# A change to a kernel

A Trainium2 kernel in raw Bass. Each change is traced through the code before it is run; then its result is given, and at the end why.

## The inputs

From the reference program:

~~~python
D_MODEL = 1024
BATCH = 1
SEQ = 512
DEPTH = 2
DEC_BATCH = 8
DEC_SEQ = 16
PAST_LEN = 256
CHUNK = 64
N_EVEN = (DEPTH + 1) // 2
N_ODD = DEPTH // 2
RMS_EPS = 1e-6
LN_EPS = 1e-5
CONF_DIM = 512
CONF_WIDTH = 31
SSD_HEADS = 8
SSD_HEAD_DIM = 64
SSD_DIM = SSD_HEADS * SSD_HEAD_DIM
SSD_STATE = 128
SSD_GROUPS = 2
SSD_CONV = 4
SSD_XBC = SSD_DIM + 2 * SSD_GROUPS * SSD_STATE
SSD_CHUNK = CHUNK
EV_PROJ = 2 * CONF_DIM + SSD_DIM + SSD_XBC + SSD_HEADS
EV_MIX = CONF_DIM + SSD_DIM
SC_DIM = 512
SC_WIDTH = 3
FOX_HEADS = 8
FOX_HEAD_DIM = 64
FOX_DIM = FOX_HEADS * FOX_HEAD_DIM
Q_BLOCK = 128
OD_PROJ = 3 * SC_DIM + 3 * FOX_DIM + FOX_HEADS
OD_MIX = SC_DIM + FOX_DIM
MEM_TOKENS = 256
MEM_HEADS = 4
MEM_HEAD_DIM = 128
MEM_DIM = MEM_HEADS * MEM_HEAD_DIM
FFN_DIM = -(-8 * D_MODEL // (3 * 256)) * 256
kernel_name = 'hybrid_stream_encoder_step'
~~~

The reference program's inputs, by name, type and shape:

~~~text
x_prompt: float32 [1, 512, 1024]
x_sample: float32 [8, 16, 1024]
state_conf_conv: float32 [1, 8, 30, 512]
state_ssd_conv: float32 [1, 8, 3, 1024]
state_ssd: float32 [1, 8, 8, 64, 128]
state_sconv: float32 [1, 8, 2, 512]
cache_fox_k: float32 [1, 8, 256, 8, 64]
cache_fox_v: float32 [1, 8, 256, 8, 64]
cache_fox_logf: float32 [1, 8, 256, 8]
cache_mem_k: float32 [2, 8, 256, 4, 128]
cache_mem_v: float32 [2, 8, 256, 4, 128]
mem_prompt: float32 [1, 256, 1024]
norm_mix_g: float32 [2, 1024]
norm_cross_g: float32 [2, 1024]
norm_mem_g: float32 [2, 1024]
norm_ffn_g: float32 [2, 1024]
ev_w_in: float32 [1, 1024, 2568]
ev_w_out: float32 [1, 1024, 1024]
conf_dw_w: float32 [1, 31, 512]
conf_dw_b: float32 [1, 512]
conf_ln_g: float32 [1, 512]
conf_ln_b: float32 [1, 512]
ssd_conv_w: float32 [1, 4, 1024]
ssd_conv_b: float32 [1, 1024]
ssd_dt_bias: float32 [1, 8]
ssd_a_log: float32 [1, 8]
ssd_d: float32 [1, 8]
ssd_norm_g: float32 [1, 512]
od_w_in: float32 [1, 1024, 3080]
od_w_out: float32 [1, 1024, 1024]
sconv_w: float32 [1, 3, 512]
fox_q_norm_g: float32 [1, 64]
fox_k_norm_g: float32 [1, 64]
fox_f_bias: float32 [1, 8]
xa_wq: float32 [2, 1024, 512]
xa_wk: float32 [2, 1024, 512]
xa_wv: float32 [2, 1024, 512]
xa_wo: float32 [2, 512, 1024]
xa_q_norm_g: float32 [2, 128]
xa_k_norm_g: float32 [2, 128]
ffn_w1: float32 [2, 1024, 2816]
ffn_w3: float32 [2, 1024, 2816]
ffn_w2: float32 [2, 2816, 1024]
~~~

## The kernel

This version passes the check below. Parts that the changes do not touch are left out, as marked.

~~~python
from contextlib import ExitStack
import numpy as np
import concourse.bass as bass
from concourse import mybir
F32 = mybir.dt.float32
F32R = mybir.dt.float32r
ALU = mybir.AluOpType
ACT = mybir.ActivationFunctionType
AX_X = mybir.AxisListType.X
P = 128
D = 1024
KD = D // P
SEQ, REQ, STEP = 512, 8, 16
NS = REQ * STEP
T = SEQ + NS
PAST = 256
HID = 2816
KH = HID // P
HALF = KH // 2
KS = 6
CONF, CW = 512, 31
XBC, XW = 1024, 4
SC, SW = 512, 3
NH = 8
HD = 64
MH, MT = 4, 256
CPROMPT, CREQ = CW - 1 + SEQ, CW - 1 + STEP
CONF_ROW = CPROMPT + REQ * CREQ
XPROMPT, XREQ = XW - 1 + SEQ, XW - 1 + STEP
XBC_ROW = XPROMPT + REQ * XREQ
SPROMPT, SREQ = SW - 1 + SEQ, SW - 1 + STEP
SC_ROW = SPROMPT + REQ * SREQ
NCH = T // P
NSEG = SEQ // P + REQ
KALL = PAST + STEP
NEG = -1e30
RING = 4
WCH = 2048
# ... lines 39 to 43 left out
for _n, _w in (("ident", P), ("ones", P), ("half", P), ("cmask", P), ("lmask", P), ("smask", P),
               ("d8", NH), ("sel", 4 * P), ("nd16", P), ("req", REQ), ("negwin", 240), ("r16", P), ("m16", STEP)):
    _place(CONST, _n, _w)
PAR = {}
for _n, _w in (("mix0", KD), ("mix1", KD), ("cross0", KD), ("cross1", KD), ("mem0", KD), ("mem1", KD),
               ("ffn0", KD), ("ffn1", KD), ("cw", 4 * CW), ("cb", 4), ("lng", 4), ("lnb", 4),
               ("xw", KD * XW), ("xb", KD), ("gn", 4), ("sw", 4 * SW), ("fq", 1), ("fk", 1),
               ("xq0", 1), ("xq1", 1), ("xk0", 1), ("xk1", 1), ("dskip", 4),
               ("dtb", 1), ("alog", 1), ("fb", 1), ("wdt", KD * NH), ("wf", KD * NH)):
    _place(PAR, _n, _w)
SCAN_TILES = 5 * (NCH - 1) + 4 + REQ
TILE = {}
# ... lines 56 to 62 stand in the diff
TILE0 = {k: v[0] for k, v in TILE.items() if k != "_"}
APPLIED, NORM, _a, _m = {}, [], 0, 0
for _n, _c in ([("mix0", 8), ("mem", 16)] + [(f"mk{l}.{j}", 0) for l in range(2) for j in range(4)]
               + [("mean", 4), ("var", 4), ("gn0", 2), ("gn1", 2), ("cross0", 8)]
               + [(f"q0.{j}", 1) for j in range(4)] + [("ffn0", 8), ("mix1", 8)]
# ... lines 68 to 70 left out
    APPLIED[_n] = _a
# ... lines 72 to 79 left out
CHUNKS, CHUNK, PIECE0 = [], {}, {"_": 0}
def _chunks(name, count, width, ends):
    CHUNK[name] = len(CHUNKS)
    CHUNKS.extend(("w_" + name, i, width, ends(i)) for i in range(count))
def _pairs(tile):
    return lambda i: TILE0[tile] + 2 * i + 2
def _cross_ffn(l):
    _chunks("q" + l, 2, WCH, _pairs("q" + l))
    _chunks("wo" + l, 4, 4 * 256, _pairs("wo" + l))
    for half in "ab":
        for name in ("up" + l + half, "down" + l + half):
            PIECE0[name] = PIECE0["_"]
            count, width = (HALF, WCH) if name[0] == "u" else (KD, HALF * P)
            PIECE0["_"] += 2 * count
            _chunks(name, count, width, lambda i: -(PIECE0[name] + 2 * i + 2))
_chunks("glu", 4, WCH, _pairs("glu"))
for _l in "01":
    _chunks("mk" + _l, 2, WCH, _pairs("mk" + _l))
    _chunks("mv" + _l, 2, WCH, lambda i, t="mv" + _l: TILE0[t] + 2)
_chunks("xbc", 4, WCH, _pairs("xbc"))
# ... lines 100 to 109 stand in the diff
NFOX = 4 * NH + REQ
NX = 10
SCALE_X = 128 ** -0.5
def build(nc, dram):
    ctx = ExitStack()
    with ctx:
        def sb(name, shape):
            return ctx.enter_context(nc.sbuf_tensor(name, shape, F32))
        def sem(name):
            return ctx.enter_context(nc.semaphore(name))
        const = sb("const", [P, CONST["_"]])
        par = sb("par", [P, PAR["_"]])
        def cst(name, rows=P):
            o, n = CONST[name]
            return const[0:rows, o:o + n]
        def pr(name, i=0, rows=P):
            o = PAR[name][0] + i
            return par[0:rows, o:o + 1]
# ... lines 128 to 132 left out
        tmp = work[:, 2:4, :]
        mkT = sb("mkT", [P, LAYERS, MH, MT])
        mv = sb("mv", [P, LAYERS, 2, 512])
        small = sb("small", [P, 8])
        stats = sb("stats", [P, 2, 8])
        csend = sb("csend", [NH, NSEG])
        cdiag = sb("cdiag", [NH, NSEG, NH])
# ... lines 140 to 148 stand in the diff
        assert 2 * KD * T + 2 * HALF * T + 4 * KD * P <= KD * T + ARENA
        class Region:
            def __init__(self, at=0):
                self.at = at
            def __call__(self, *shape, rows=P):
                n = int(np.prod(shape))
                v = arena[0:rows, self.at:self.at + n]
                self.at += n
                assert self.at <= ARENA, self.at
                names = "abcd"[:len(shape)]
                if len(shape) > 1:
                    v = v.rearrange(f"p ({' '.join(names)}) -> p {' '.join(names)}",
                                    **{c: s for c, s in zip(names[1:], shape[1:])})
                return v
# ... lines 163 to 180 left out
        Lm = r(NH, P)
        ysc = r(4, P)
        assert r.at <= scan_room
        r = Region(scan_room + 4 * T)
        Pm = r(NH, P)
# ... lines 186 to 207 stand in the diff
        xkc = r(4, 2, MH, MT)
        xvc = r(4, 2, 2, 512)
        xqb = r(REQ, 320)
        wf = work[:, :, :].rearrange("p a b -> p (a b)")
        fP = wf[:, 0:3 * 512].rearrange("p (b m) -> p b m", b=3)
# ... lines 213 to 215 left out
        G = [ctx.enter_context(nc.psum_tensor(f"G{i}", [P, 1024], F32)) for i in range(2)]
        S = ctx.enter_context(nc.psum_tensor("S", [P, 2, 512], F32))
        Q = ctx.enter_context(nc.psum_tensor("Q", [P, 2, 512], F32))
        QF = Q[:, :, :].rearrange("p a b -> p (a b)")
        HT = T // 2
# ... lines 221 to 226 stand in the diff
        chunk_in = [sem(f"chunk_in{i}") for i in range(RING)]
        tile_done = sem("tile_done")
        read = [sem(f"read{i}") for i in range(2)]
        S_done, Q_done = sem("S_done"), sem("Q_done")
        S_read = [sem(f"S_read{i}") for i in range(2)]
        Q_read = [sem(f"Q_read{i}") for i in range(2)]
        act_self, dve_self = sem("act_self"), sem("dve_self")
        sq_ready, sq_used = sem("sq_ready"), sem("sq_used")
        added = sem("added")
        stat_read, rstd_ready = sem("stat_read"), sem("rstd_ready")
        applied = sem("applied")
        mk_applied, pool_self = sem("mk_applied"), sem("pool_self")
        small_ready, outs = sem("small_ready"), sem("outs")
        conv, xconv, xbc_done = sem("conv"), sem("xconv"), sem("xbc_done")
        mixed = sem("mixed")
        dt_abs, dt_log, cs_ready, de_ready = map(sem, ("dt_abs", "dt_log", "cs_ready", "de_ready"))
        state_in, xdte_ready, gated, hT_zero = map(sem, ("state_in", "xdte_ready", "gated", "hT_zero"))
        fdif_ready = sem("fdif_ready")
        neg_ready, prob_ready, qblk_ready = map(sem, ("neg_ready", "prob_ready", "qblk_ready"))
        keys_in = [sem(f"keys_in{i}") for i in range(2)]
        values_in = [sem(f"values_in{i}") for i in range(2)]
        xcache_in = [sem(f"xcache_in{i}") for i in range(4)]
        sc_in, flog_in, f_abs, f_log, f_ready, fcum_ready, gbc = map(
            sem, ("sc_in", "flog_in", "f_abs", "f_log", "f_ready", "fcum_ready", "gbc"))
        block = ctx.enter_context(nc.Block())
        CONV_OUTS = 8 + 16
        SCAN_OUTS = CONV_OUTS + 2 + 2
        ODD_OUTS = SCAN_OUTS + 8 + 3
        def tile_wait(eng, n):
            eng.wait_ge(tile_done, n + 1)
        def read_wait(eng, n):
            eng.wait_ge(read[n % 2], n // 2 + 1)
        def padded(buf, j, pad, prompt, req, off):
            a = buf[:, j, off:off + SEQ]
            b = buf[:, j, prompt:prompt + REQ * req].rearrange("p (r t) -> p r t", r=REQ)
            return a, b[:, :, off:off + STEP]
# ... lines 263 to 275 stand in the diff
        def _(sp):
            sp.dma_start(const[:, :], dram["const"]).then_inc(const_in, 16)
            for k in range(0, KD, 2):
                sp.dma_start(x[:, k:k + 2, :], dram["x"][:, k:k + 2, :]).then_inc(x_in[k // 2], 16)
            sp.dma_start(par[:, :], dram["par"]).then_inc(par_in, 16)
            def load(c, idx, free):
                array, _, width, _ = CHUNKS[c]
                if free is not None:
                    done, count = free
                    sp.wait_ge(done, count)
                sp.dma_start(ring[:, c % RING, 0:width], dram[array][idx].rearrange("a p n -> (a p) n"))\
                    .then_inc(chunk_in[c % RING], 16)
            def slot_free(c):
                if c < RING:
                    return None
                count = CHUNKS[c - RING][3]
                return (tile_done, count) if count > 0 else (split, -count)
# ... lines 293 to 299 stand in the diff
                    loops = count // RING
                    with sp.Fori(1, loops) as i:
                        for u in range(RING):
                            load(c + u, bass.ds(i * RING + u, 1),
                                 (split, i * (2 * RING) + (PIECE0[name] + 2 * (u + 1 - RING))))
# ... lines 305 to 311 left out
        def _(pool):
            stores = [0]
            def store(dst, src):
                pool.dma_start(dst, src).then_inc(outs, 16)
                stores[0] += 1
            def stores_landed():
                pool.wait_ge(outs, 16 * stores[0])
# ... lines 319 to 353 left out
            read_wait(pool, TILE0["scan"] + 5 * (NCH - 1) - 1)
# ... lines 355 to 358 left out
            stores_landed()
            assert stores[0] == SCAN_OUTS
            def cross_caches(l, after):
                tile_wait(pool, after)
                for n in range(4):
# ... lines 364 to 373 stand in the diff
                    pool.wait_ge(S_done, 2 * NCH + NX + 4 * NH + rq - 1)
                pool.dma_start(kc[:, rq % 2], dram["fox_k"][rq]).then_inc(keys_in[rq % 2], 16)
            def fox_values(rq):
                if rq >= 2:
                    tile_wait(pool, TILE0["fo"] + 4 * NH + rq - 2)
                pool.dma_start(vc[:, rq % 2], dram["fox_v"][rq]).then_inc(values_in[rq % 2], 16)
            for rq in range(2):
                fox_keys(rq)
                fox_values(rq)
            pool.wait_ge(sc_in, 16 * 4)
            for j in range(4):
                read_wait(pool, TILE0["cgu"] + 2 * j + 1)
                store(dram["o_sc_p"][:, j], cgu[:, j, SEQ:SEQ + SW - 1])
                store(dram["o_sc_s"][:, j], cgu[:, j, SPROMPT:].rearrange(
                    "p (r t) -> p r t", r=REQ)[:, :, STEP:])
            pool.wait_ge(applied, APPLIED["fqk.7"])
            store(dram["o_fk"], fqk[:, 4:8, :])
            for c in range(NCH):
                read_wait(pool, TILE0["fv"] + c)
            store(dram["o_fv"], fv)
            pool.wait_ge(f_ready, 1)
            store(dram["o_fl"], fl)
# ... lines 396 to 409 left out
        def _(pe):
# ... lines 411 to 417 left out
            def begin(n, before=None):
                pe.wait_ge(read[n % 2], n // 2 if before is None else before)
                return G[n % 2]
            def project(n, wslot, col, KT, rhs, cols=256, width=T, normed=None):
                out = begin(n)
                wide = min(512, width)
                for k in range(KT):
                    if normed is not None:
                        pe.wait_ge(applied, normed + k)
                    w = ring[:, wslot, k * cols + col:k * cols + col + P]
                    first, last = k == 0, k == KT - 1
                    m = mm(out[:, 0:wide], w, rhs(k)[:, 0:wide], first, last)
# ... lines 430 to 436 stand in the diff
                pe.wait_ge(split, p + 1)
                for k in range(KT):
# ... lines 439 to 445 stand in the diff
                                   k == 0 and start == 0 and wpart + xpart == 0,
                                   stop and k == KT - 1 and wpart == 1)
                m.then_inc(tile_done if stop else half_used, 1)
            def rows(buf):
                return lambda k: buf[:, k, :]
            def stat(k, tiles, ones, width=T, src=None):
                if k == 0:
                    pe.wait_ge(stat_read, nstat[0])
                    for b in range(2):
                        pe.wait_ge(Q_read[b], nQ[b])
                    nstat[0] += 1
                if src is None:
                    pe.wait_ge(sq_ready, nready[0] + 1)
                    src = sq[:, nready[0] % 2, :]
                    nready[0] += 1
                wide = min(512, width)
                m = mm(QF[:, 0:wide], ones, src[:, 0:wide], k == 0, k == tiles - 1)
                if width > 512:
                    m = mm(QF[:, 512:width], ones, src[:, 512:width], k == 0, k == tiles - 1)
                m.then_inc(sq_used, 1)
# ... lines 466 to 473 left out
            def projections(name, tiles, KT, rhs, cols=256, after=None, norm=None):
                normed = APPLIED[norm] - KD + 1 if norm else None
                for n in range(tiles):
                    if n % 2 == 0:
                        s = chunk(CHUNK[name] + n // 2)
                    project(TILE0[name] + n, s, n % 2 * P, KT, rhs, cols=cols, normed=None if n else normed)
                    if after:
                        after(n)
            def residual_stat(norms):
                pe.wait_ge(added, SUM_ADDS * (norms + 1))
# ... lines 484 to 494 stand in the diff
                m.then_inc(tile_done, 1)
            def frame_major(n, lhs, sa, sc):
                out = begin(n)
                for k in range(KD):
# ... lines 499 to 502 left out
                m.then_inc(tile_done, 1)
            for k in range(KD):
                stat(k, KD, ones)
            projections("glu", 8, KD, rows(h), norm="mix0",
                        after=lambda n: n == 1 and [stat(k, KD, ones, MT) for k in range(KD)])
# ... lines 508 to 527 left out
            for v in range(2):
                for c in range(NCH):
                    at = (v * NCH + c) * NH
                    m = nc.tensor.transpose(out[:, at:at + NH], dtb[:, 1 + v, c * P:(c + 1) * P],
                                            ident[0:NH, 0:NH])
            m.then_inc(tile_done, 1)
# ... lines 534 to 541 left out
            for c in range(NCH):
# ... lines 543 to 583 left out
                if run:
                    pe.wait_ge(state_in, 16)
                    for rq in range(REQ):
                        for j in range(4):
                            at = SEQ + rq * STEP
# ... lines 589 to 611 left out
            def cross_and_ffn(l):
# ... lines 613 to 643 left out
                def values(it):
# ... lines 645 to 647 left out
                    for sl in range(2):
# ... lines 649 to 655 left out
                        for e in range(2):
                            for hh in range(MH):
                                at = e * 64 + hh * STEP
# ... lines 659 to 662 left out
                    m.then_inc(tile_done, 1)
# ... lines 664 to 674 left out
                for half in "ab":
                    t0, p0 = TILE0[f"up{l}{half}"], PIECE0[f"up{l}{half}"]
# ... lines 677 to 682 left out
                    t0, p0 = TILE0[f"down{l}{half}"], PIECE0[f"down{l}{half}"]
                    read_wait(pe, t0 - 2 * HALF + 2 * KS - 1)
                    def down(j, i=0, before=None):
                        n, p = t0 + j, i * 4 + (p0 + 2 * j)
                        split_product(n, 0, p, KS, gs, before=before, stop=False)
                        read_wait(pe, t0 - 1)
                        split_product(n, 1, p + 1, HALF - KS, gs, start=KS)
                    with pe.Fori(0, KD // 2) as i:
                        for j in range(2):
                            down(j, i, before=i + (t0 + j) // 2)
                if l == 0:
                    residual_stat(2)
            pe.wait_ge(mixed, 4)
# ... lines 696 to 712 stand in the diff
            def fox_scores(it):
                b = it % 2
                fill_S(b)
                if it < 4 * NH:
# ... lines 717 to 725 left out
                else:
                    rq = it - 4 * NH
                    old, new = S[:, b, 0:PAST], S[:, b, PAST:PAST + P]
                    pe.wait_ge(qblk_ready, 1 + rq + 1)
                    pe.wait_ge(keys_in[rq % 2], 16 * (rq // 2 + 1))
# ... lines 731 to 752 left out
            def fox_values(it):
# ... lines 754 to 763 left out
                else:
                    rq = it - 4 * NH
                    pe.wait_ge(values_in[rq % 2], 16 * (rq // 2 + 1))
# ... lines 767 to 771 left out
                m.then_inc(tile_done, 1)
            for it in range(NFOX + 3):
                if it < NFOX:
                    fox_scores(it)
                if 2 <= it <= NFOX + 1:
                    fox_transposes(it - 2)
                if it >= 3:
# ... lines 779 to 785 stand in the diff
            nsq, nsum, nstat, nself = [0], [0], [0], [0]
            def A(*a, **k):
                return nc.scalar.activation(*a, **k)
            def own(ins):
                ins.then_inc(act_self, 1)
                nself[0] += 1
                act.wait_ge(act_self, nself[0])
            def square(src, width=T):
                if nsq[0] >= 2:
                    act.wait_ge(sq_used, SUMMED[nsq[0] - 2])
                A(sq[:, nsq[0] % 2, 0:width], src, ACT.Square).then_inc(sq_ready, 1)
                nsq[0] += 1
            def sums(tiles):
# ... lines 799 to 801 left out
                if m >= 2:
                    by_pool, count = NORM[m - 2]
                    act.wait_ge(mk_applied if by_pool else applied, count)
                nstat[0] += 1
                return rstd[:, m % 2, :]
            def inv_std(tiles, scale, eps=0, width=T):
                r = sums(tiles)[:, 0:width]
                A(r, QF[:, 0:width], ACT.Ln, scale=scale, bias=small[:, eps:eps + 1]).then_inc(stat_read, 1)
                act.wait_ge(stat_read, nstat[0])
                A(r, r, ACT.Exp, scale=-0.5).then_inc(rstd_ready, 1)
# ... lines 812 to 823 stand in the diff
                        inv_std(1, scale, width=width)
                inv_std(1, scale, width=width)
            def high_part(name, u, s, done, count, i=0):
                c = CHUNK[name] + u
                if s == 0:
                    act.wait_ge(chunk_in[c % RING], i * 16 + 16 * (c // RING + 1))
                act.wait_ge(done, count)
                src, hi, _ = piece(name, u, s)
                A(hi, src, ACT.Copy).then_inc(high, 1)
            def residual_square(norms, n, j):
# ... lines 834 to 836 left out
                else:
                    act.wait_ge(added, SUM_ADDS * norms + max(1, j - 2))
                    A(sq[:, nsq[0] % 2, :], x[:, j, :], ACT.Square).then_inc(sq_ready, 1)
# ... lines 840 to 851 left out
            t0 = TILE0["glu"]
            for j in range(4):
                if j >= 2:
                    read_wait(act, t0 + 2 * (j - 2) + 1)
# ... lines 856 to 922 left out
            def cross_and_ffn(l):
# ... lines 924 to 926 left out
                def exps(it):
# ... lines 928 to 930 left out
                    for sl in range(2):
                        m = A(xP[:, it % 3, sl, :], S[:, b, sl * MT:(sl + 1) * MT], ACT.Exp, scale=SCALE_X,
                              bias=stats[:, b, 2 + sl:3 + sl], accum_out=stats[:, b, 4 + sl:5 + sl])
                    m.then_inc(S_read[b], 1)
                def turned(it):
                    b, i = it % 2, first + it
                    act.wait_ge(Q_done, 2 * NCH + i + 1)
                    if it >= 2:
                        tile_wait(act, TILE0[f"xo{l}"] + it - 2)
# ... lines 940 to 948 left out
                for k in range(KD):
                    act.wait_ge(h_raw, KD * l + k + 1)
                    A(hs[:, 0, k, :], raw_tile(k), ACT.Copy).then_inc(h_hi, 1)
                def gate(j, n, step=0):
                    act.wait_ge(read[(n + 1) % 2], step * RING + (n - 3) // 2 + 1)
                    act.wait_ge(tile_done, step * (2 * RING) + n + 1)
                    A(tmp[:, j % 2, :], GF[n % 2], ACT.Silu).then_inc(read[n % 2], 1)
                for half in "ab":
                    up, down = f"up{l}{half}", f"down{l}{half}"
                    t0 = TILE0[up]
                    def tiles(u, i=0):
# ... lines 960 to 970 left out
                    for j in range(KD):
                        nxt = (down, j + 1) if j < KD - 1 else (f"up{l}b", 0)
                        if j < KD - 1 or half == "a":
                            high_part(*nxt, 0, half_used, KD * (2 * l + (half == "b")) + j + 1)
                            high_part(*nxt, 1, tile_done, TILE0[down] + j + 1)
                        if l == 0 and half == "b":
                            residual_square(2, TILE0[down] + j, j)
# ... lines 978 to 994 stand in the diff
                b, i, w = it % 2, NX + it, fox_width(it)
                act.wait_ge(neg_ready, i + 1)
                act.wait_ge(Q_done, 2 * NCH + i - 2)
                A(fP[:, it % 3, 0:w], S[:, b, 0:w], ACT.Exp, bias=stats[:, b, 2:3],
                  accum_out=stats[:, b, 4:5]).then_inc(S_read[b], 1)
            def fox_turned(it):
                b, i, w = it % 2, NX + it, fox_width(it)
                act.wait_ge(Q_done, 2 * NCH + i + 1)
                if it >= 2:
                    tile_wait(act, TILE0["fo"] + it - 2)
# ... lines 1005 to 1014 left out
        def _(dve):
            v = nc.vector
            nself, nnorm, nadd = [0], [0], [0]
            def own(ins):
                ins.then_inc(dve_self, 1)
                nself[0] += 1
                dve.wait_ge(dve_self, nself[0])
            def norm(pairs, gain, width=T):
                m = nnorm[0]
                dve.wait_ge(rstd_ready, m + 1)
                for j, (dst, src) in enumerate(pairs):
                    v.scalar_tensor_tensor(out=dst, in0=src, scalar=gain(j), in1=rstd[:, m % 2, 0:width],
                                           op0=ALU.mult, op1=ALU.mult).then_inc(applied, 1)
                nnorm[0] += 1
            def norm_x(name):
                norm([(h[:, k, :], x[:, k, :]) for k in range(KD)], lambda k: pr(name, k))
            def add_residual(name, after=None):
                for j in range(KD):
                    n = TILE0[name] + j
                    tile_wait(dve, n)
# ... lines 1035 to 1052 left out
            def low_part(name, u, s, i=0):
                dve.wait_ge(high, i * (2 * RING) + (PIECE0[name] + 2 * u + s + 1))
                src, hi, lo = piece(name, u, s)
                v.tensor_tensor(lo, src, hi.bitcast(F32), ALU.subtract).then_inc(split, 1)
# ... lines 1057 to 1084 left out
            dst = [d for j in range(4) for d in (acc[:, j, 0:SEQ], runs(acc[:, j, SEQ:T]))]
            for i, d in enumerate(dst):
                src = padded(aglu, i // 2, 0, CPROMPT, CREQ, 0)[i % 2]
                v.tensor_scalar(d, src, pr("cw", i // 2 * CW), pr("cb", i // 2), ALU.mult, ALU.add)\
                    .then_inc(conv, 1)
            with dve.Fori(1, CW) as w:
                for i, d in enumerate(dst):
                    j = i // 2
                    if i % 2 == 0:
                        src = aglu[:, j, bass.ds(w, SEQ)]
                    else:
                        src = aglu[:, j, CPROMPT:].rearrange("p (r t) -> p r t", r=REQ)[:, :, bass.ds(w, STEP)]
# ... lines 1097 to 1214 left out
            def cross_and_ffn(l):
# ... lines 1216 to 1221 left out
                for hh in range(MH):
                    ins = v.tensor_copy(xqb[:, :, hh * 80:hh * 80 + STEP], runs(xq[:, hh, SEQ:T]))
# ... lines 1224 to 1239 left out
                def results(it):
# ... lines 1241 to 1243 left out
                    if it < 8:
                        qt, hh = it // 2, 2 * (it % 2)
                        ins = v.tensor_copy(xo[:, hh:hh + 2, qt * P:(qt + 1) * P],
                                            o[:, 0:2 * P].rearrange("p (s q) -> p s q", s=2))
                    else:
                        for sl in range(2):
                            at = SEQ + (2 * (it - 8) + sl) * 2 * STEP
                            for e in range(2):
                                src = o[:, sl * P + e * 64:sl * P + e * 64 + 64]
                                ins = v.tensor_copy(xo[:, :, at + e * STEP:at + (e + 1) * STEP],
# ... lines 1254 to 1265 left out
                for k in range(KD + 1):
# ... lines 1267 to 1271 left out
                    if k:
                        dve.wait_ge(h_hi, KD * l + k)
                        v.tensor_tensor(hs[:, 1, k - 1, :], raw_tile(k - 1), hs[:, 0, k - 1, :].bitcast(F32),
                                        ALU.subtract).then_inc(applied, 1)
                nnorm[0] += 1
                gf = gs[:, :, :, :].rearrange("p a k t -> p a (k t)")
                def gated_tile(j, n, step=0):
                    at = bass.ds(step * (RING * T) + j * T, T)
                    raw, hi, lo = tmp[:, j % 2, :], gf[:, 0, at], gf[:, 1, at]
                    own = step * (2 * RING) + (nself[0] + 2 * j)
                    dve.wait_ge(read[n % 2], step * RING + n // 2 + 1)
                    dve.wait_ge(tile_done, step * (2 * RING) + n + 2)
                    v.tensor_tensor(raw, raw, GF[(n + 1) % 2], ALU.mult).then_inc(dve_self, 1)
                    dve.wait_ge(dve_self, own + 1)
                    v.tensor_copy(hi, raw).then_inc(dve_self, 1)
                    dve.wait_ge(dve_self, own + 2)
                    v.tensor_tensor(lo, raw, hi.bitcast(F32), ALU.subtract).then_inc(read[(n + 1) % 2], 1)
                for half in "ab":
                    up, down = f"up{l}{half}", f"down{l}{half}"
                    t0 = TILE0[up]
                    def tiles(u, i=0):
# ... lines 1293 to 1302 left out
                    for j in range(KD):
# ... lines 1304 to 1308 left out
                        tile_wait(dve, n)
                        v.tensor_tensor(x[:, j, :], x[:, j, :], GF[n % 2], ALU.add).then_inc(read[n % 2], 1)
                        if l == 0 and half == "b":
                            add_square(down, j)
                        if split_next:
                            low_part(*nxt, 1)
# ... lines 1315 to 1320 stand in the diff
                tile_wait(dve, n + 1)
# ... lines 1322 to 1366 stand in the diff
            def head_factors(hh):
# ... lines 1368 to 1381 stand in the diff
                head_factors(hh)
            def fox_queries(rq):
                b = rq % 2
                if rq >= 2:
                    dve.wait_ge(S_done, 2 * NCH + NX + 4 * NH + rq - 1)
                for e in range(2):
                    half = slice(64 * e, 64 * e + 64)
# ... lines 1389 to 1396 left out
            def fox_maxima(it):
                b, i = it % 2, NX + it
                dve.wait_ge(S_done, 2 * NCH + i + 1)
                own(v.tensor_reduce(stats[:, b, 0:1], S[:, b, 0:fox_width(it)], AX_X, ALU.max))
                v.tensor_scalar(stats[:, b, 2:3], stats[:, b, 0:1], -1.0, None, ALU.mult).then_inc(neg_ready, 1)
            def fox_normalise(it):
                b, i, w = it % 2, NX + it, fox_width(it)
                dve.wait_ge(S_read[b], NCH + i // 2 + 1)
# ... lines 1405 to 1407 left out
            def fox_results(it):
                n = TILE0["fo"] + it
                tile_wait(dve, n)
                if it < 4 * NH:
                    hh, qt = FOX_ITEMS[it]
                    half = slice(64 * (hh % 2), 64 * (hh % 2) + 64)
                    ins = v.tensor_copy(h[half, 4 + hh // 2, qt * P:(qt + 1) * P], G[n % 2][half, 0:P])
                else:
                    at = SEQ + (it - 4 * NH) * STEP
                    for e in range(2):
                        half = slice(64 * e, 64 * e + 64)
                        ins = v.tensor_copy(h[half, 4:8, at:at + STEP],
                                            G[n % 2][half, 0:P].rearrange("p (j c) -> p j c", j=4)
# ... lines 1421 to 1426 stand in the diff
                    fox_maxima(it)
                if it < 4 * NH and it % 4 == 0 and 2 <= it // 4 + 1 < NH:
                    head_factors(it // 4 + 1)
                if 1 <= it <= NFOX:
# ... lines 1431 to 1439 left out
def _weights(w, width=256):
# ... lines 1441 to 1466 left out
def kernel(**inputs):
# ... lines 1468 to 1482 left out
    taps = lambda w: w.reshape(w.shape[0], -1, P).transpose(2, 1, 0).reshape(P, -1)
# ... lines 1484 to 1490 left out
    put("sw", taps(a["sconv_w"][0]))
    put("fq", np.tile(a["fox_q_norm_g"][0], 2)[:, None])
    put("fk", np.tile(a["fox_k_norm_g"][0], 2)[:, None])
# ... lines 1494 to 1531 left out
        for i, half in enumerate("ab"):
# ... lines 1533 to 1555 left out
    fk = r["o_fk"].transpose(2, 1, 0).reshape(T, NH, HD)
    fv = r["o_fv"].transpose(1, 0, 2).reshape(T, NH, HD)
    fl = r["o_fl"].T
# ... lines 1559 to 1571 left out
~~~

## The check

Each version is built for the chip and then run in the instruction-level simulator with its race detector on. The run must end, and the outputs must be finite and agree with the reference within bounds. A version can fail by a data race, a semaphore race, a deadlock, NaN or inf, wrong values, a read of memory that it has not written, or a refusal by the build. The simulator fills memory that was never written with NaN and refuses most reads of bytes that still belong to an earlier tile.

## Change 1, to the kernel above

~~~diff
--- before.py
+++ after.py
@@ -56,7 +56,7 @@
 for _n, _c in (("glu", 8), ("mk0", 4), ("mv0", 2), ("mk1", 4), ("mv1", 2), ("xbc", 8), ("dt", 1), ("z", 4),
                ("tok", 2), ("scan", SCAN_TILES), ("evout", 8),
                ("q0", 4), ("xo0", 10), ("wo0", 8), ("up0a", KH), ("down0a", 8), ("up0b", KH), ("down0b", 8),
-               ("cgu", 8), ("f", 1), ("gb", 4), ("fqk", 8), ("fv", NCH),
+               ("f", 1), ("fv", NCH), ("cgu", 8), ("gb", 4), ("fqk", 8),
                ("fo", 4 * NH + REQ), ("odout", 8),
                ("q1", 4), ("xo1", 10), ("wo1", 8), ("up1a", KH), ("down1a", 8), ("up1b", KH), ("down1b", 8)):
     _place(TILE, _n, _c)
@@ -100,10 +100,11 @@
 _chunks("z", 2, WCH, _pairs("z"))
 _chunks("evout", 4, WCH, _pairs("evout"))
 _cross_ffn("0")
-_chunks("cgu", 4, WCH, _pairs("cgu"))
-_chunks("gb", 2, WCH, _pairs("gb"))
-_chunks("fqk", 4, WCH, _pairs("fqk"))
 _chunks("fv", 2, WCH, lambda i: TILE0["fv"] + NCH)
+for _n, _c in (("cgu", 4), ("gb", 2), ("fqk", 4)):
+    PIECE0[_n] = PIECE0["_"]
+    PIECE0["_"] += 2 * _c
+    _chunks(_n, _c, WCH, lambda i, p=PIECE0[_n]: -(p + 2 * i + 2))
 _chunks("odout", 4, WCH, _pairs("odout"))
 _cross_ffn("1")
 FOX_ITEMS = [(h, qt) for h in range(NH) for qt in range(4)]
@@ -140,9 +141,14 @@
         decay = sb("decay", [P, NSEG, NH])
         toks = sb("toks", [P, 2, NCH, NH])
         ARENA = 24064
-        with nc.sbuf_tensor("h", [P, KD, T], F32) as h:
-            with nc.sbuf_tensor("arena", [P, ARENA], F32) as arena:
-                pass
+        with nc.sbuf_tensor("front", [P, KD * T + ARENA], F32) as front:
+            h = front[:, 0:KD * T].rearrange("p (k t) -> p k t", k=KD)
+            arena = front[:, KD * T:]
+        CGU_AT, HS1_AT = KD * T // 2, KD * T // 2 + 4 * SC_ROW
+        with ExitStack() as over:
+            over.enter_context(nc.sbuf_tensor("gated_rows", [P, HS1_AT], F32))
+            hs1 = over.enter_context(nc.sbuf_tensor("h1_split", [P, 2, KD, T], F32R))
+            ws1 = over.enter_context(nc.sbuf_tensor("w1_split", [P, 2, 2, KD * P], F32R))
         hs = ctx.enter_context(nc.sbuf_tensor("h_split", [P, 2, KD, T], F32R))
         gs = ctx.enter_context(nc.sbuf_tensor("g_split", [P, 2, HALF, T], F32R))
         ws = ctx.enter_context(nc.sbuf_tensor("w_split", [P, 2, 2, KD * P], F32R))
@@ -186,22 +192,25 @@
         Ee = r(4, P)
         assert r.at <= xbcc_at
         r = Region()
-        cgu = r(4, SC_ROW)
-        cacc = r(4, T)
+        cacc = h[:, 0:4, :]
+        cgu = front[:, CGU_AT:HS1_AT].rearrange("p (j s) -> p j s", j=4)
+        r = Region(HS1_AT - KD * T + 2 * KD * T + 4 * KD * P)
         fqk = r(8, T)
         fv = r(NCH, 512)
+        fcp = r(SEQ, rows=NH)
+        fl = r(T, rows=NH)
+        fx = r(T, rows=NH)
+        split_end = HS1_AT + KD * T + 4 * KD * P
+        r = Region(HS1_AT - KD * T)
         kc = r(2, 4, PAST)
         vc = r(2, 2, 512)
         qblk = r(2, 640)
-        flog_at = r.at
         flog = r(REQ, KALL, rows=NH)
+        fcr = r(REQ, KALL, rows=NH)
+        fqd = r(2, NH, STEP, rows=NH)
         BR = 32 + NH
-        fdif = arena[:, flog_at:flog_at + 4 * SEQ].rearrange("p (b f s) -> p b f s", b=2, f=2)
-        assert 4 * SEQ <= REQ * KALL
-        fcr = r(REQ, KALL, rows=NH)
-        fcp = r(SEQ, rows=NH)
-        fl = r(T, rows=NH)
-        fqd = r(2, NH, STEP, rows=NH)
+        fdif = r(2, 2, SEQ)
+        assert r.at <= split_end
         r = Region()
         xq = r(4, T)
         xo = r(4, T)
@@ -221,6 +230,7 @@
         GF = [G[i][:, 512 - HT:512 + HT] for i in range(2)]
         high, split = sem("high"), sem("split")
         half_used = sem("half_used")
+        h1_hi, h1_split = sem("h1_hi"), sem("h1_split")
         h_raw, h_hi = sem("h_raw"), sem("h_hi")
         const_in, par_in, mem_in, pads_in = map(sem, ("const_in", "par_in", "mem_in", "pads_in"))
         x_in = [sem(f"x_in{i}") for i in range(KD // 2)]
@@ -263,13 +273,14 @@
         def raw_tile(k):
             return (tmp, sq)[k // 2 % 2][:, k % 2, :]
         def piece(name, u, s):
-            up = name[0] == "u"
+            up, buf = name[0] != "d", ws if name[0] in "ud" else ws1
             w = ring[:, (CHUNK[name] + u) % RING, 0:WCH if up else HALF * P]\
                 .rearrange("p (k n) -> p k n", k=KD if up else HALF)
             src = w[:, :, s * P:(s + 1) * P] if up else w[:, s * KS:HALF if s else KS]
             KT = src.shape[1]
-            parts = [ws[:, s, part, 0:KT * P].rearrange("p (k n) -> p k n", k=KT) for part in range(2)]
+            parts = [buf[:, s, part, 0:KT * P].rearrange("p (k n) -> p k n", k=KT) for part in range(2)]
             return src, parts[0], parts[1]
+        PIECES1 = [(name, j // 2, j % 2) for name, n in (("cgu", 8), ("gb", 4), ("fqk", 8)) for j in range(n)]
         def runs(ap):
             return ap.rearrange("p (r t) -> p r t", r=REQ)
         @block.sync
@@ -293,7 +304,7 @@
             c = 0
             while c < len(CHUNKS):
                 name, idx = CHUNKS[c][0][2:], CHUNKS[c][1]
-                if name in PIECE0:
+                if name.startswith(("up", "down")):
                     count = HALF if name[0] == "u" else KD
                     for u in range(RING):
                         load(c + u, slice(u, u + 1), slot_free(c + u))
@@ -364,10 +375,24 @@
                     pool.dma_start(xkc[:, n], dram["mem_k"][l, n]).then_inc(xcache_in[n], 16)
                     pool.dma_start(xvc[:, n], dram["mem_v"][l, n]).then_inc(xcache_in[n], 16)
             cross_caches(0, TILE0["evout"])
-            tile_wait(pool, TILE0["cgu"])
+            for k in range(KD):
+                pool.wait_ge(h1_hi, k + 1)
+                nc.gpsimd.tensor_tensor(hs1[:, 1, k, :], h[:, k, :], hs1[:, 0, k, :].bitcast(F32), ALU.subtract)\
+                    .then_inc(h1_split, 1)
+            def low_part(q):
+                pool.wait_ge(high, PIECE0["cgu"] + q + 1)
+                name, u, s = PIECES1[q]
+                src, hi, lo = piece(name, u, s)
+                nc.gpsimd.tensor_tensor(lo, src, hi.bitcast(F32), ALU.subtract).then_inc(split, 1)
+            low_part(0)
+            low_part(1)
+            tile_wait(pool, TILE0["fv"] + NCH - 1)
             for j in range(4):
                 pool.dma_start(cgu[:, j, SPROMPT:].rearrange("p (r t) -> p r t", r=REQ)[:, :, 0:SW - 1],
                                dram["sc_state"][:, j]).then_inc(sc_in, 16)
+            for q in range(2, len(PIECES1)):
+                low_part(q)
+            tile_wait(pool, TILE0["fqk"] + 7)
             pool.dma_start(flog[:, :, 0:PAST], dram["fox_logf"]).then_inc(flog_in, 16)
             def fox_keys(rq):
                 if rq >= 2:
@@ -430,7 +455,7 @@
                     if width > 512:
                         m = mm(out[:, 512:width], w, rhs(k)[:, 512:width], first, last)
                 m.then_inc(tile_done, 1)
-            def split_product(n, slot, p, KT, rhs, before=None, normed=None, start=0, stop=True):
+            def split_product(n, slot, p, KT, rhs, weights=ws, before=None, normed=None, start=0, stop=True):
                 if start == 0:
                     begin(n, before)
                 out = GF[n % 2]
@@ -439,7 +464,7 @@
                     if normed is not None:
                         pe.wait_ge(applied, normed + k)
                     for wpart, xpart in ((0, 0), (0, 1), (1, 0)):
-                        w = ws[:, slot, wpart, k * P:(k + 1) * P]
+                        w = weights[:, slot, wpart, k * P:(k + 1) * P]
                         for f in range(2):
                             fr = slice(f * HT, (f + 1) * HT)
                             m = mm(out[:, fr], w, rhs[:, xpart, start + k, fr],
@@ -484,11 +509,13 @@
                 nready[0] += KD - 1
                 stat(0, 2, ones, src=rstd[:, nstat[0] % 2, :])
                 stat(1, 2, ones)
-            def narrow(name, wname):
+            def narrow(name, wname, normed=None):
                 out = begin(TILE0[name])
                 pe.wait_ge(par_in, 16)
                 o = PAR[wname][0]
                 for k in range(KD):
+                    if normed is not None:
+                        pe.wait_ge(applied, normed + k)
                     w = par[:, o + k * NH:o + (k + 1) * NH]
                     mm(out[0:NH, 0:512], w, h[:, k, 0:512], k == 0, k == KD - 1)
                     m = mm(out[0:NH, 512:T], w, h[:, k, 512:T], k == 0, k == KD - 1)
@@ -696,17 +723,22 @@
             pe.wait_ge(applied, APPLIED["gn1"])
             projections("evout", 8, KD, rows(h))
             cross_and_ffn(0)
-            projections("cgu", 8, KD, rows(h), norm="mix1")
-            narrow("f", "wf")
-            projections("gb", 4, KD, rows(h))
-            projections("fqk", 8, KD, rows(h), after=lambda n: n and stat(0, 1, cst("half")))
-            stat(0, 1, cst("half"))
+            narrow("f", "wf", APPLIED["mix1"] - KD + 1)
             sa, sc = chunk(CHUNK["fv"]), chunk(CHUNK["fv"] + 1)
             for c in range(NCH):
                 frame_major(TILE0["fv"] + c, lambda k: h[:, k, c * P:(c + 1) * P], sa, sc)
+            pe.wait_ge(h1_split, KD)
+            t0, p0 = TILE0["cgu"], PIECE0["cgu"]
+            with pe.Fori(0, 6) as i:
+                for j in range(2):
+                    split_product(t0 + j, j, i * 2 + (p0 + j), KD, hs1, ws1, before=i + (t0 + j) // 2)
+            t0, p0 = TILE0["fqk"], PIECE0["fqk"]
+            for j in range(8):
+                split_product(t0 + j, j % 2, p0 + j, KD, hs1, ws1)
+                if j:
+                    stat(0, 1, cst("half"))
+            stat(0, 1, cst("half"))
             pe.wait_ge(applied, APPLIED["fqk.7"])
-            read_wait(pe, TILE0["fv"] + NCH - 2)
-            read_wait(pe, TILE0["fv"] + NCH - 1)
             pe.wait_ge(fcum_ready, 1)
             pe.wait_ge(stat_read, nstat[0])
             nd16 = cst("nd16", NH)
@@ -779,7 +811,7 @@
                     fox_values(it - 3)
             read_wait(pe, TILE0["fo"] + NFOX - 2)
             read_wait(pe, TILE0["fo"] + NFOX - 1)
-            projections("odout", 8, KD, lambda k: (cacc if k < 4 else h)[:, k, :])
+            projections("odout", 8, KD, rows(h))
             cross_and_ffn(1)
         @block.scalar
         def _(act):
@@ -812,12 +844,14 @@
             def residual_inv_std(tiles):
                 A(small[:, 5:6], small[:, 2:3], ACT.Ln)
                 inv_std(tiles, 1.0 / D)
-            def evacuate(dst, n, func=ACT.Copy, width=T):
+            def evacuate(dst, n, func=ACT.Copy, width=T, out=G):
                 tile_wait(act, n)
-                A(dst, G[n % 2][:, 0:width], func).then_inc(read[n % 2], 1)
-            def head_norms(dst, n0, tiles, scale, width=T):
+                A(dst, out[n % 2][:, 0:width], func).then_inc(read[n % 2], 1)
+            def head_norms(dst, n0, tiles, scale, width=T, out=G, after=None):
                 for j in range(tiles):
-                    evacuate(dst(j), n0 + j, width=width)
+                    evacuate(dst(j), n0 + j, width=width, out=out)
+                    if after:
+                        after(j)
                     read_wait(act, n0 + j)
                     square(dst(j), width)
                     if j:
@@ -978,17 +1012,31 @@
             residual_squares(0, "evout")
             cross_and_ffn(0)
             residual_inv_std(2)
+            for k in range(KD):
+                act.wait_ge(applied, APPLIED["mix1"] - KD + k + 1)
+                A(hs1[:, 0, k, :], h[:, k, :], ACT.Copy).then_inc(h1_hi, 1)
             t0 = TILE0["cgu"]
+            def high_part1(q):
+                if q < len(PIECES1):
+                    high_part(*PIECES1[q], tile_done, t0 + max(0, q - 1))
+            for q in range(2):
+                name, u, s = PIECES1[q]
+                high_part(name, u, s, tile_done, TILE0["down0b"] + KD)
+            act.wait_ge(f_abs, 1)
+            own(A(fx, fx, ACT.Exp, scale=-1.0))
+            A(fx, fx, ACT.Ln, bias=small[0:NH, 2:3]).then_inc(f_log, 1)
+            for c in range(NCH):
+                evacuate(fv[:, c, :], TILE0["fv"] + c, width=512)
             for j in range(4):
                 if j >= 2:
                     read_wait(act, t0 + 2 * (j - 2) + 1)
-                evacuate(tmp[:, j % 2, :], t0 + 2 * j)
-            act.wait_ge(f_abs, 1)
-            own(A(tmp[0:NH, 1, :], tmp[0:NH, 1, :], ACT.Exp, scale=-1.0))
-            A(tmp[0:NH, 1, :], tmp[0:NH, 1, :], ACT.Ln, bias=small[0:NH, 2:3]).then_inc(f_log, 1)
-            head_norms(lambda j: fqk[:, j, :], TILE0["fqk"], 8, 1.0 / HD)
-            for c in range(NCH):
-                evacuate(fv[:, c, :], TILE0["fv"] + c, width=512)
+                evacuate(tmp[:, j % 2, :], t0 + 2 * j, out=GF)
+                high_part1(2 * j + 2)
+                high_part1(2 * j + 3)
+            for q in range(8, 12):
+                high_part1(q + 2)
+            head_norms(lambda j: fqk[:, j, :], TILE0["fqk"], 8, 1.0 / HD, out=GF,
+                       after=lambda j: high_part1(14 + j))
             def fox_width(it):
                 return (FOX_ITEMS[it][1] + 1) * P if it < 4 * NH else 384
             def fox_exps(it):
@@ -1315,6 +1363,34 @@
             add_residual("evout")
             cross_and_ffn(0)
             norm_x("mix1")
+            n = TILE0["f"]
+            tile_wait(dve, n)
+            v.tensor_scalar(fl, G[n % 2][0:NH, 0:T], pr("fb", 0, NH), None, ALU.add).then_inc(read[n % 2], 1)
+            read_wait(dve, n)
+            v.scalar_tensor_tensor(out=fx, in0=fl, scalar=-1.0, in1=fl, op0=ALU.mult, op1=ALU.max)\
+                .then_inc(f_abs, 1)
+            dve.wait_ge(f_log, 1)
+            v.scalar_tensor_tensor(out=fl, in0=fl, scalar=0.0, in1=fx, op0=ALU.min, op1=ALU.subtract)\
+                .then_inc(f_ready, 1)
+            dve.wait_ge(f_ready, 1)
+            own(v.tensor_tensor_scan(out=fcp, data0=one.broadcast_to([NH, SEQ]), data1=fl[:, 0:SEQ], initial=0.0,
+                                     op0=ALU.mult, op1=ALU.add))
+            taps = [0]
+            def short_conv(j):
+                dve.wait_ge(sc_in, 16 * 4)
+                read_wait(dve, TILE0["cgu"] + 2 * j + 1)
+                for w in range(SW):
+                    for i in range(2):
+                        out = (cacc[:, j, 0:SEQ], runs(cacc[:, j, SEQ:T]))[i]
+                        src = padded(cgu, j, 0, SPROMPT, SREQ, w)[i]
+                        if w == 0:
+                            ins = v.tensor_scalar(out, src, pr("sw", j * SW), None, ALU.mult)
+                        else:
+                            dve.wait_ge(gbc, taps[0] - 1)
+                            ins = v.scalar_tensor_tensor(out=out, in0=src, scalar=pr("sw", j * SW + w), in1=out,
+                                                         op0=ALU.mult, op1=ALU.add)
+                        ins.then_inc(gbc, 1)
+                        taps[0] += 1
             for j in range(4):
                 n = TILE0["cgu"] + 2 * j
                 read_wait(dve, n)
@@ -1322,45 +1398,19 @@
                 if j == 0:
                     v.memset(cgu[:, :, 0:SW - 1], 0.0)
                 a, b = padded(cgu, j, SW - 1, SPROMPT, SREQ, SW - 1)
-                v.tensor_tensor(a, tmp[:, j % 2, 0:SEQ], G[(n + 1) % 2][:, 0:SEQ], ALU.mult)
-                v.tensor_tensor(b, runs(tmp[:, j % 2, SEQ:T]), runs(G[(n + 1) % 2][:, SEQ:T]), ALU.mult)\
+                v.tensor_tensor(a, tmp[:, j % 2, 0:SEQ], GF[(n + 1) % 2][:, 0:SEQ], ALU.mult)
+                v.tensor_tensor(b, runs(tmp[:, j % 2, SEQ:T]), runs(GF[(n + 1) % 2][:, SEQ:T]), ALU.mult)\
                     .then_inc(read[(n + 1) % 2], 1)
-            n = TILE0["f"]
-            tile_wait(dve, n)
-            v.tensor_scalar(tmp[0:NH, 0, :], G[n % 2][0:NH, 0:T], pr("fb", 0, NH), None, ALU.add)\
-                .then_inc(read[n % 2], 1)
-            read_wait(dve, n)
-            v.scalar_tensor_tensor(out=tmp[0:NH, 1, :], in0=tmp[0:NH, 0, :], scalar=-1.0, in1=tmp[0:NH, 0, :],
-                                   op0=ALU.mult, op1=ALU.max).then_inc(f_abs, 1)
-            dve.wait_ge(sc_in, 16 * 4)
-            read_wait(dve, TILE0["cgu"] + 5)
-            read_wait(dve, TILE0["cgu"] + 7)
-            done = 0
-            for w in range(SW):
-                for i in range(8):
-                    j = i // 2
-                    out = (cacc[:, j, 0:SEQ], runs(cacc[:, j, SEQ:T]))[i % 2]
-                    src = padded(cgu, j, 0, SPROMPT, SREQ, w)[i % 2]
-                    if w == 0:
-                        ins = v.tensor_scalar(out, src, pr("sw", j * SW), None, ALU.mult)
-                    else:
-                        dve.wait_ge(gbc, done - 7)
-                        ins = v.scalar_tensor_tensor(out=out, in0=src, scalar=pr("sw", j * SW + w), in1=out,
-                                                     op0=ALU.mult, op1=ALU.add)
-                    ins.then_inc(gbc, 1)
-                    done += 1
-            dve.wait_ge(f_log, 1)
-            v.scalar_tensor_tensor(out=fl, in0=tmp[0:NH, 0, :], scalar=0.0, in1=tmp[0:NH, 1, :],
-                                   op0=ALU.min, op1=ALU.subtract).then_inc(f_ready, 1)
-            dve.wait_ge(f_ready, 1)
-            dve.wait_ge(flog_in, 16)
-            own(v.tensor_copy(flog[:, :, PAST:KALL], runs(fl[:, SEQ:T])))
-            v.tensor_tensor_scan(out=fcp, data0=one.broadcast_to([NH, SEQ]), data1=fl[:, 0:SEQ], initial=0.0,
-                                 op0=ALU.mult, op1=ALU.add)
-            for rq in range(REQ):
-                ins = v.tensor_tensor_scan(out=fcr[:, rq, :], data0=one.broadcast_to([NH, KALL]), data1=flog[:, rq, :],
-                                           initial=0.0, op0=ALU.mult, op1=ALU.add)
-            own(ins)
+                if j:
+                    short_conv(j - 1)
+            short_conv(3)
+            dve.wait_ge(gbc, taps[0])
+            for j in range(4):
+                n = TILE0["gb"] + j
+                tile_wait(dve, n)
+                v.tensor_tensor(cacc[:, j, :], cacc[:, j, :], GF[n % 2], ALU.mult).then_inc(read[n % 2], 1)
+            for j in range(8):
+                norm([(fqk[:, j, :],) * 2], lambda _: small[:, 4:5] if j < 4 else pr("fk"))
             own(v.memset(fdif, 0.0))
             v.memset(fdif[32:BR, :, 0, :], -1.0)
             v.memset(fdif[0:NH, :, 1, :], 1.0).then_inc(fcum_ready, 1)
@@ -1368,14 +1418,14 @@
                 one_hot = cst("d8", NH)[:, hh:hh + 1]
                 v.tensor_scalar(fdif[0:NH, hh % 2, 0, :], fcp, one_hot, None, ALU.mult)
                 v.tensor_scalar(fdif[32:BR, hh % 2, 1, :], fcp, one_hot, None, ALU.mult).then_inc(fdif_ready, 1)
-            v.memset(qblk, 0.0)
-            dve.wait_ge(gbc, done)
-            for j in range(4):
-                n = TILE0["gb"] + j
-                tile_wait(dve, n)
-                v.tensor_tensor(cacc[:, j, :], cacc[:, j, :], G[n % 2][:, 0:T], ALU.mult).then_inc(read[n % 2], 1)
-            for j in range(8):
-                norm([(fqk[:, j, :],) * 2], lambda _: small[:, 4:5] if j < 4 else pr("fk"))
+            def request_sums():
+                v.memset(qblk, 0.0)
+                dve.wait_ge(flog_in, 16)
+                own(v.tensor_copy(flog[:, :, PAST:KALL], runs(fl[:, SEQ:T])))
+                for rq in range(REQ):
+                    ins = v.tensor_tensor_scan(out=fcr[:, rq, :], data0=one.broadcast_to([NH, KALL]),
+                                               data1=flog[:, rq, :], initial=0.0, op0=ALU.mult, op1=ALU.add)
+                own(ins)
             dve.wait_ge(applied, APPLIED["fqk.7"])
             dve.wait_ge(fcum_ready, 1)
             for hh in range(2):
@@ -1421,6 +1471,10 @@
                                             [:, :, STEP * e:STEP * (e + 1)])
                 ins.then_inc(read[n % 2], 1)
             for it in range(NFOX + 3):
+                if it == 8:
+                    request_sums()
+                if it == 3:
+                    dve.wait_ge(outs, 16 * (SCAN_OUTS + 8))
                 if 0 <= it + 1 - 4 * NH < REQ:
                     fox_queries(it + 1 - 4 * NH)
                 if it < NFOX:
~~~

### Trace

1. Hunks in order.
- TILE: `f`, `fv` move ahead of `cgu`.
- CHUNKS: `fv` first; `cgu`, `gb`, `fqk` get PIECE0 ranges and are freed by `split`.
- Memory: one `front`; overlays `gated_rows`, `hs1`, `ws1`.
- Regions: `cacc` inside `h`, `cgu` from there to just past its end; new `fx`; `fqk`, `fv`, `fcp`, `fl`, `kc`, `vc`, `qblk`, `flog`, `fcr`, `fqd`, `fdif` move.
- Semaphores `h1_hi`, `h1_split`; `piece` picks `ws1`; `PIECES1`.
- SP: only up/down chunks loop.
- Pool: low parts of `hs1` and weights; `sc_state` and `flog` loads moved.
- PE: `weights` argument; `narrow` takes `normed`; new order; `odout` reads `h`.
- ACT: high parts, `f` and `fv` work first, GF evacuations.
- DVE: `f` work first, per-j `short_conv`, `gb` and norms before `fdif`, `request_sums` at it 8, a wait on `outs` at it 3.

2. Tile numbers. Through evout there are 75 tiles; q0, xo0, wo0 reach 97, up0a 119, down0a 127, up0b 149, down0b 157. Then f=157, fv=158..162, cgu=163..170, gb=171..174, fqk=175..182, fo=183. The moved group still holds 26 tiles, so the parity of `fo` is unchanged.

3. Space. KD*T=5120 and SC_ROW=658, so CGU_AT=2560 and HS1_AT=5192. `hs1` is front 5192..15432 and `ws1` 15432..19528. The upper region starts at arena 14408, which is front 19528: fqk to 19528, fv to 22088, fcp 22600, fl 23240, fx 23880, under 24064. The lower one starts at 72: kc 2120, vc 4168, qblk 5448, flog 7624, fcr 9800, fqd 10056, fdif 12104, under split_end 14408. It all fits. `cacc` is front 0..2560 and `cgu` 2560..5192, so `cgu` covers `h[:, 4:8]`.

4. Are `hs1` and `ws1` written while layer 0's split buffers are still read? ACT copies wait for `applied` of mix1, which follows every down0b residual add. Pieces 0 and 1 wait for `TILE0["down0b"] + KD` = 157. PE has finished with `gs` and `ws` by then.

5. PE loop. i=0: tiles 163, 164, `before` = 81, 82, pieces p0, p0+1. i=3: 169, 170, `before` 84, 85, which equals n//2. i=5: 173, 174, pieces p0+10, p0+11. fqk then takes pieces 12..19, slots j%2. The slot matches `s` in `piece`. GF is columns 192..832, so each half of 320 stays in one bank.

6. Weight slot reuse. Piece q waits for tile_done t0+q-1, so tile q-2 is complete. ACT order: 0, 1; j=0 gives 2, 3; j=3 gives 8, 9; q=8..11 gives 10..13; head norms give 14..19. Could ACT stall on a tile whose piece it has not made? Piece 13 needs tile 11, whose piece 11 came earlier, and DVE empties gb tiles after `short_conv(3)`. In head norms, piece 14+j needs tile 12+j, just evacuated. No cycle appears.

7. Ring. cgu chunk 2 replaces fv chunk 0, freed at tile_done 163; gb chunk 0 replaces cgu chunk 0, freed at `split`, after both low parts. odout chunks replace fqk's. `split` is now incremented by Pool as well as DVE, but Pool's first follows `high` past 157 tiles, after PE consumed every DVE one; DVE's later ones follow fqk. The phases are separate.

8. `f` path. `fl` is re-read after `read_wait(dve, n)`; ACT takes `fx` after `f_abs`; DVE waits for `f_log`, then `f_ready` before the scan. `fcp` is covered by `own`. `fdif` overlays hs1/ws1, and its memset follows the last fqk norm, hence PE's last product. `request_sums` waits for `flog_in`, and `qblk` is first used at it=31.

9. short_conv. Each j issues 6 instructions. At w=1, i=0, the wait is gbc ≥ taps-1, which covers the write two earlier. The last total is 24, waited before gb. The gate rows for j are covered by the read wait on tile 164+2j.

10. The `sc_state` DMA writes cgu columns lying in `h[:, 4:8]`. Before it: `tile_wait(pool, TILE0["fv"] + NCH - 1)`. That closes PE's reads, and h1_hi closes ACT's. Pool's own reads of `h[:, k]` increment `h1_split`, on which only PE waits, after fv. Between Pool's k=7 subtract and the DMA stand two low parts with waits on `high`, none on `h1_split`. The Trainium skill says a following Pool instruction is not held by the former's completion on all cores, so this write-after-read is only lightly guarded. It remains a possible data race.

11. Fox results write `h[half, 4 + hh // 2, ...]`, over cgu. The stores of `o_sc_p`, `o_sc_s` read cgu by DMA. The guard is `dve.wait_ge(outs, 16 * (SCAN_OUTS + 8))` at it=3, where the first result (it-3=0) can be written. SCAN_OUTS = 24+4 = 28, so the wait is for 576.

12. Who can raise `outs` to 576? Up to 28 stores, `stores_landed()` brings it to 448. Pool then issues 8 sc stores and, with no `stores_landed()` between them, waits for `applied` fqk.7 and issues `o_fk`, then `o_fv`, then after f_ready `o_fl`, all on `outs`. DVE itself waits for fqk.7 before entering the loop, so by it=3 those three may be in flight or landed. Eleven stores can total 176 over 448; the wait needs 128. Three later stores give 48, so 80 from the sc stores is enough: five landed, three still reading cgu.

13. Does queue order close this? The Trainium skill's DMA page says completion is not FIFO per issuing engine, and that two DMAs in flight on one semaphore can satisfy a count meant for the first. Nor does the read wait on cgu tiles, which only precedes the stores. Nothing printed holds the later three until the eight have landed. The value 576 can be met by different increments, and DVE may then overwrite `h[:, 4]` under a store.

14. Remaining: `odout` with `rows(h)` finds cacc in h[0:4] and fox results in h[4:8]. The waits for `fv` read in PE went, but begin counts and the product order cover G.

15. Weighing: deadlock, space and value checks close. Two open places remain: Pool's unguarded read before the sc_state DMA, which same-queue order may excuse, and the wait on `outs` at 576, which eleven outstanding stores can meet in several ways. The second is the firmer fault and holds on the structure of every schedule; the forecast is a semaphore race at that wait.

Verdict before the run: it fails with a semaphore race (chance of passing: 17 in 100).

### Result

The version failed with a data race.

~~~text
RaceCondition: Single-core race (core 0)
WRITE(front) without proper synchronization with prior op READ(front) which is Pool instruction #76, but this WRITE is only synchronized with Pool instructions through #42. The current op is SDMA packets on SWDGE queue 0 (qPoolDynamic) engines 0,1,2,3,4,5,6,7,8,9,10,11,12,13,14,15 (#50 on engine 0).
Prior Instruction I-479 :  PL TensorTensor wait:S[h1_hi]>=5 out=[dt.float32r@h1_split_set+7680:[[10240, 128], [1, 640]]] in=[dt.float32@front_set+2560:[[29184, 128], [1, 640]], dt.float32@h1_split_set+2560:[[10240, 128], [1, 640]]] op=AluOpType.subtract  update:S[h1_split]++1
Current Instruction I-491 :  PL DMACopy wait:S[tile_done]>=163 out=[dt.float32@front_set+3074:[[29184, 128], [18, 8], [1, 2]]] in=[dt.float32@in_sc_state_set:[[64, 128], [2, 8], [1, 2]]] queue=qPoolDynamic mode=Copy oob_is_err=True cce_op=AluOpType.bypass single_packet=False ant_dge_precooked=False  update:S[sc_in]+=16
~~~

## Trying a fix

Step 10 found it: I-479 is Pool's k=4 subtract, reading `h[:, 4]` at front 2560; I-491 writes front 3074 after only `tile_done` 163. A `h1_split` wait must precede the DMA. Steps 12 and 13's shared `outs` count needs `stores_landed()` before `o_fk`.

~~~diff
--- before.py
+++ after.py
@@ -388,4 +388,5 @@
             low_part(1)
             tile_wait(pool, TILE0["fv"] + NCH - 1)
+            pool.wait_ge(h1_split, KD)
             for j in range(4):
                 pool.dma_start(cgu[:, j, SPROMPT:].rearrange("p (r t) -> p r t", r=REQ)[:, :, 0:SW - 1],
@@ -412,4 +413,5 @@
                 store(dram["o_sc_s"][:, j], cgu[:, j, SPROMPT:].rearrange(
                     "p (r t) -> p r t", r=REQ)[:, :, STEP:])
+            stores_landed()
             pool.wait_ge(applied, APPLIED["fqk.7"])
             store(dram["o_fk"], fqk[:, 4:8, :])
~~~

Eight `h1_split` increments complete all Pool reads of `h` before the first `sc_state` DMA. `stores_landed()` waits for 36 stores, 576, so the three later stores are ordered after the increments that DVE counts. Neither wait needs later work, so no deadlock appears, and no space changes. The remaining risk is the change's many overlays, some resting on left-out lines; their printed handoffs hold by way of semaphores such as `tile_done`, `split` and `read`. Chance of passing: 77 in 100.

The patched version passed the check.

The run confirms that the patched version passes; it was not run on a chip. The `h1_split` wait cures the reported race: the first `sc_state` load now follows all eight Pool subtracts. `stores_landed()` keeps `o_fk` from being issued until the eight sc stores have landed, so that overlap is given up. No run tested that hunk alone, so its need rests on the code.

## Why change 1 failed

The Trainium skill's GPSIMD page gives the rule: a Pool instruction's completion holds back what waits on its semaphore, and does not hold back the next Pool instruction. Before the change `cgu` lay in `arena`, apart from `h`, and the Pool subtracts did not exist.

Whether a chip is exposed too is not shown here; it would be if a core still reading its share could see `sc_state` bytes and give a wrong low part of `h`. Five Pool instructions and the fv wait lie between, so any such window is probably narrow.

The trace in hindsight. Step 15 went wrong. Step 10 had quoted the right pair and noted that no wait on `h1_split` stands before the load, then called it "only lightly guarded"; step 15 let "same-queue order" excuse it. No printed line guards it, and step 10 had just cited the rule that refuses that excuse. The load also comes in program order before every `outs` store at issue.

Step 15's `outs` fault is a missing order in the code: the three later stores' increments come neither after DVE's wait nor after the increments it is meant to count. Harm needs them to arrive while sc stores are still reading. Step 12's split, with all 48 later increments counted and three sc stores still reading, cannot occur. All 16 engines post one increment for each of these stores as a strongly ordered write, so an engine's increment for a later store follows its own part of the sc stores; all 48 would mean that the eight had landed. The engines are not ordered against each other, though: while one engine is still at its first sc store, the other 15 can give 120 sc increments and eight for `o_fk`, which make the 128 with no sc store fully landed.

That second fault is likely real by the order in the code; no run shows it. The tile numbers, region sums and the count of stores issued in steps 2, 3 and 12 recount correctly.

To carry over. When a DMA's target shares bytes with rows that a Pool instruction reads or writes, look for a wait before the DMA that follows that instruction's completion, such as one on its own semaphore, even when both are issued from Pool. A wait on another engine's progress helps only if that progress, directly or through other waits, comes after the Pool instruction's completion.
